# A change to a kernel

A Trainium2 kernel in Tile. Each change is traced through the code before it is run; then its result is given, and at the end why.

## The inputs

From the reference program:

~~~python
D_MODEL = 2048
BATCH = 1
SEQ = 128
DEPTH = 2
DEC_BATCH = 1
DEC_SEQ = 128
PAST_LEN = 128
GRID_W = 64
HEAD_DIM = 128
NA_HEADS = 4
GQA_Q_HEADS = 8
GQA_KV_HEADS = 2
GQA_GROUP = GQA_Q_HEADS // GQA_KV_HEADS
DIFF_HEADS = 4
DIFF_QK_DIM = HEAD_DIM // 2
NA_KH = 8
NA_KW = 16
NA_QC = NA_KW
NA_CB = 2 * NA_KW
Q_BLOCK = 128
D_FF = 4 * D_MODEL
ROPE_THETA = 10000.0
EPS = 1e-6
N_MOD = 6
NEG_BIG = -1e30
NA_W = NA_HEADS * HEAD_DIM
GQA_QW = GQA_Q_HEADS * HEAD_DIM
GQA_KVW = GQA_KV_HEADS * HEAD_DIM
DIFF_W = DIFF_HEADS * HEAD_DIM
D_IN = 3 * NA_W + GQA_QW + 2 * GQA_KVW + 3 * DIFF_W
D_MIX = NA_W + GQA_QW + DIFF_W
IN_SPLITS = (NA_W, 2 * NA_W, 3 * NA_W,
             3 * NA_W + GQA_QW,
             3 * NA_W + GQA_QW + GQA_KVW,
             3 * NA_W + GQA_QW + 2 * GQA_KVW,
             3 * NA_W + GQA_QW + 2 * GQA_KVW + DIFF_W,
             3 * NA_W + GQA_QW + 2 * GQA_KVW + 2 * DIFF_W)
kernel_name = "hybrid_diffusion_prefix_trunk_step"
~~~

The reference program's inputs, by name, type and shape:

~~~text
x_prompt: float32 [1, 128, 2048]
x_sample: float32 [1, 128, 2048]
c: float32 [1, 2048]
cache_na_k: float32 [1, 2, 128, 4, 128]
cache_na_v: float32 [1, 2, 128, 4, 128]
cache_gqa_k: float32 [1, 2, 128, 2, 128]
cache_gqa_v: float32 [1, 2, 128, 2, 128]
cache_diff_k: float32 [1, 2, 128, 4, 128]
cache_diff_v: float32 [1, 2, 128, 4, 128]
c_ctx: float32 [2048]
w_ada: float32 [2, 2048, 12288]
b_ada: float32 [2, 12288]
norm_g: float32 [2, 4, 2048]
w_in: float32 [2, 2048, 4608]
w_out: float32 [2, 2048, 2048]
na_rpb: float32 [2, 4, 15, 31]
gqa_q_g: float32 [2, 128]
gqa_k_g: float32 [2, 128]
diff_lam: float32 [2, 4, 64]
diff_g: float32 [2, 128]
w_up: float32 [2, 2048, 8192]
w_down: float32 [2, 8192, 2048]
~~~

## The kernel

This version passes the check below. Parts that the changes do not touch are left out, as marked.

~~~python
import math
from contextlib import ExitStack
import numpy as np
import concourse.bass as bass
import concourse.tile as tile
from concourse import mybir
from concourse._compat import with_exitstack
F32 = mybir.dt.float32
F32R = mybir.dt.float32r
BF16 = mybir.dt.bfloat16
AF = mybir.ActivationFunctionType
ALU = mybir.AluOpType
AX = mybir.AxisListType
PSUM = bass.MemoryType.PSUM
DRAM = bass.MemoryType.DRAM
L = 2
D = 2048
P = 128
KT = D // P
EPS = 1e-6
NEG = -1e30
NRAW = 5
NW = 3
NTMP = 3
NB = 4
NB0, TAIL = 0, 3
DV0, DV1, NDV = 10, 112, 3
NACC = 4
N3, N2 = 8, 16
C_ID, C_SEL, C_GC, C_GS, C_DC, C_DS, C_MK, C_LO, C_SV, C_END = 0, 128, 160, 288, 416, 480, 544, 608, 609, 865
def _consts():
    c = np.zeros((P, C_END), np.float32)
    c[:, C_ID:C_ID + P] = np.eye(P, dtype=np.float32)
    for g in range(4):
        for v in range(2):
            c[32 * g + v, C_SEL + v] = c[32 * g + v, C_SEL + 2 + v] = 1.0
            for r in (v, 2 + v):
                c[32 * g + r, C_SV + P * v:C_SV + P * (v + 1)] = 1.0
            c[32 * g + 2 + v, C_LO] = -1.0
    t = np.arange(P)
    for half, co, so in ((32, C_GC, C_GS), (16, C_DC, C_DS)):
        inv = (np.float32(10000.0) ** (-np.arange(half, dtype=np.float32) / np.float32(half))).astype(np.float32)
        for ab, pos in enumerate((t // 64, t % 64)):
            ang = (pos.astype(np.float32)[:, None] * inv[None, :]).astype(np.float32)
            cs, sn = np.cos(ang).astype(np.float32), np.sin(ang).astype(np.float32)
            o = 2 * half * ab
            c[:, co + o:co + o + half] = cs
            c[:, co + o + half:co + o + 2 * half] = cs
            c[:, so + o:so + o + half] = -sn
            c[:, so + o + half:so + o + 2 * half] = sn
    qc = (t % 64)[:, None]
    kc = np.arange(64)[None, :]
    ws = np.clip(qc - 8, 0, 48)
    c[:, C_MK:C_MK + 64] = np.where((kc >= ws) & (kc < ws + 16), np.float32(0.0), np.float32(NEG))
    return c
@with_exitstack
def trunk(ctx: ExitStack, tc: tile.TileContext, I, O):
    nc = tc.nc
    pe, act, dve, pool = nc.tensor, nc.scalar, nc.vector, nc.gpsimd
    const = ctx.enter_context(tc.tile_pool(name="const", bufs=1))
    wp = ctx.enter_context(tc.tile_pool(name="wp", bufs=1))
    sp = ctx.enter_context(tc.tile_pool(name="sp", bufs=1))
    ps = ctx.enter_context(tc.tile_pool(name="ps", bufs=1, space=PSUM))
    dp = ctx.enter_context(tc.tile_pool(name="dp", bufs=1, space=DRAM))
    def sb(shape, tag, bufs=1, dt=F32):
        return sp.tile(shape, dt, tag=tag, bufs=bufs, name=tag)
    def psm():
        return ps.tile([P, 512], F32, tag="m", bufs=7 - NACC, name="m")
    cs = const.tile([P, C_SV], F32, name="cs")
    ident = cs[:, C_ID:C_ID + P]
    sv = const.tile([P, 2 * P], F32R, name="sv")
    x = [None, None]
    xd = [I["xp"], I["xs"]]
    sT = const.tile([P, KT, 32], F32, name="sT")
    baT = const.tile([P, L, 96], F32, name="baT")
    ngT = const.tile([P, L, 4, KT], F32, name="ngT")
    hf = const.tile([P, 8], F32, name="hf")
    mods = [[const.tile([P, KT, 2], F32, name=f"mod{l}_{i}") for i in range(4)] for l in range(L)]
    biasB = const.tile([P, 4, P], F32, name="biasB")
    bcs = const.tile([P, 3, P], F32, name="bcs")
    lam = const.tile([P, 1], F32, name="lam")
    ssA = [const.tile([P, 2, 4], F32, name=f"ssA{i}") for i in range(2)]
    st1 = const.tile([P, 8], F32, name="st1")
    def rstd(out, ss, n, width):
        dve.tensor_scalar(out, ss, 1.0 / n, EPS, ALU.mult, ALU.add)
        pool.tensor_tensor(out, out, hf[:, 0:width], ALU.pow)
    def tr(out, in_):
        pe.transpose(out, in_, ident)
    def startup():
# ... lines 90 to 92 left out
        svf = sb([P, 512], "tmp", NTMP)
# ... lines 94 to 102 left out
    def ada_mm(l, sec, blk, kq, raw):
        if kq == 0:
            ada_live["ps"] = ps.tile([P, 512], F32, tag="ada", bufs=1, name="ada")
        pa = ada_live["ps"]
        for g in range(4):
            pe.matmul(pa[32 * g:32 * g + 32, :], sT[:, 4 * kq + g, :], raw[:, g * 512:(g + 1) * 512],
                      start=(kq == 0), stop=(kq == 3), tile_position=(0, 32 * g))
        if kq == 3:
            pt = sb([P, 512], "pt")
            act.activation(pt, pa, AF.Copy)
            fast.append(ada_post(l, sec, blk, pt))
    gcs = {}
    def ada_post(l, sec, blk, pt):
        if sec in (2, 5):
            w = 0 if sec == 2 else 1
            if blk == 0:
                gb = sb([P, 512], "gb")
                gg = sb([P, 512], "gg")
                nc.sync.dma_start(gb, I["gb"][l, w])
                nc.sync.dma_start(gg, I["gg"][l, w])
                gcs[(l, w)] = (sb([P, 512], "gc", dt=F32R), gb, gg)
            gc, gb, gg = gcs[(l, w)]
            yield
            m = psm()
            r = slice(32 * blk, 32 * blk + 32)
            pe.matmul(m[r, :], cs[:, C_SEL:C_SEL + 32], pt, start=True, stop=True, tile_position=(0, 32 * blk))
            yield
            t, h = sb([P, 512], "tmp", NTMP), sb([P, 512], "tmp", NTMP, F32R)
            dve.tensor_tensor(t[r, :], m[r, :], gb[r, :], ALU.add)
            dve.tensor_tensor(t[r, :], t[r, :], gg[r, :], ALU.mult)
            act.activation(h[r, :], t[r, :], AF.Copy)
            dve.scalar_tensor_tensor(gc[r, :], h[r, :].bitcast(F32), cs[r, C_LO:C_LO + 1], t[r, :], ALU.mult, ALU.add)
        else:
            yield
            m = psm()
            for j in range(4):
                tr(m[:, j * P:(j + 1) * P], pt[:, j * P:(j + 1) * P])
            yield
            red = st1[:, 0:8].rearrange("p (j v) -> p j v", v=2)
            dve.tensor_reduce(red, m.rearrange("p (j g c) -> p j c g", g=4, c=32)[:, :, 0:2, :], AX.X, ALU.add)
            mod_fin(l, sec, blk, red)
    def mod_fin(l, sec, blk, red):
        w = 0 if sec < 3 else 1
        is_sc = sec in (1, 4)
        dst = mods[l][2 * w + (0 if is_sc else 1)]
        k0 = 4 * blk
        for v in range(2):
            b = baT[:, l, 16 * sec + k0:16 * sec + k0 + 4]
            o = dst[:, k0:k0 + 4, v]
            if is_sc:
                dve.scalar_tensor_tensor(o, red[:, :, v], 1.0, b, ALU.add, ALU.add)
                dve.tensor_tensor(o, o, ngT[:, l, 2 * w, k0:k0 + 4], ALU.mult)
            else:
                dve.tensor_tensor(o, red[:, :, v], b, ALU.add)
    sB = [None, None]
    dv_live = {}
    def load_sb():
        for v in range(2):
            sB[v] = sb([P, D], "stg", 4)
            nc.sync.dma_start(sB[v], I["crow"][v:v + 1, :].to_broadcast([P, D]))
        for v in range(2):
            act.activation(sB[v], sB[v], AF.Silu)
    def dv_mul(l, sec, blk, j, raw, release):
        if j == 0:
            dv_live["a"] = sb([P, 4, 2, 2], "aacc", 2)
        a = dv_live["a"]
        for v in range(2):
            for h in range(2):
                c = slice(h * 1024, (h + 1) * 1024)
                o = raw[:, c] if v else sb([P, 1024], "tmp", NTMP, BF16)
                dve.scalar_tensor_tensor(o, raw[:, c], 1.0, sB[v][:, c], ALU.mult, ALU.mult,
                                         accum_out=a[:, j, v, h:h + 1])
                if v and h:
                    release()
                yield
        if j == 3:
            red = st1[:, 0:8].rearrange("p (j v) -> p j v", v=2)
            dve.tensor_reduce(red, a, AX.X, ALU.add)
            if sec in (2, 5):
                yield from gate_fin(l, sec, blk, red)
            else:
                mod_fin(l, sec, blk, red)
    def gate_fin(l, sec, blk, red):
        w = 0 if sec == 2 else 1
        gt = sb([P, 4, 32], "ck")
        dve.memset(gt, 0.0)
        k0 = 4 * blk
        for v in range(2):
            dve.tensor_tensor(gt[:, :, v], red[:, :, v], baT[:, l, 16 * sec + k0:16 * sec + k0 + 4], ALU.add)
            dve.tensor_tensor(gt[:, :, v], gt[:, :, v], ngT[:, l, 2 * w + 1, k0:k0 + 4], ALU.mult)
        dve.tensor_copy(gt[:, :, 2:4], gt[:, :, 0:2])
        if blk == 0:
            gcs[(l, w)] = (sb([P, 512], "gc", dt=F32R),)
        gc = gcs[(l, w)][0]
        yield
        m = psm()
        r = slice(32 * blk, 32 * blk + 32)
        for j in range(4):
            pe.matmul(m[r, j * P:(j + 1) * P], gt[:, j, :], ident, start=True, stop=True,
                      tile_position=(0, 32 * blk))
        yield
        h = sb([P, 512], "tmp", NTMP, F32R)
        act.activation(h[r, :], m[r, :], AF.Copy)
        dve.scalar_tensor_tensor(gc[r, :], h[r, :].bitcast(F32), cs[r, C_LO:C_LO + 1], m[r, :], ALU.mult, ALU.add)
    XT = [None] * 4
    xr = [None, None]
    nt = [None]
    def new_xt():
        for f in range(4):
            XT[f] = sb([P, 4, 2, 256], f"XT{f}", dt=F32R)
    def make_xt(l, w, f):
        scl, sh = mods[l][2 * w], mods[l][2 * w + 1]
        c = slice(512 * f, 512 * f + 512)
        for s in range(2):
            r = xr[s][:, s:s + 1]
            xn, t = nt[0][:, 2 * s], nt[0][:, 2 * s + 1]
            if s == 0:
                dve.tensor_scalar(xn, x[s][:, c], r, None, ALU.mult)
            else:
                act.activation(xn, x[s][:, c], AF.Copy, scale=r)
            m = psm()
            for j in range(4):
                k = 4 * f + j
                tr(m[:, j * P:(j + 1) * P], xn[:, j * P:(j + 1) * P])
            step = 2 if f == 0 else 4
            for j in range(4):
                k = 4 * f + j
                jc = slice(j * P, (j + 1) * P)
                if s == 0:
                    dve.tensor_scalar(t[:, jc], m[:, jc], scl[:, k, s:s + 1], sh[:, k, s:s + 1], ALU.mult, ALU.add)
                else:
                    act.activation(t[:, jc], m[:, jc], AF.Identity, bias=sh[:, k, s:s + 1], scale=scl[:, k, s:s + 1])
                if (j + 1) % step == 0:
                    j0 = j + 1 - step
                    tv = t[:, j0 * P:(j + 1) * P].rearrange("p (j q) -> p j q", j=step)
                    hi = XT[f][:, j0:j + 1, 0, s * P:(s + 1) * P]
                    act.activation(hi, tv, AF.Copy)
                    dve.tensor_tensor(XT[f][:, j0:j + 1, 1, s * P:(s + 1) * P], tv, hi.bitcast(F32), ALU.subtract)
    def pre_norm_first():
        nt[0] = sb([P, 4, 512], "big", 5)
        for s in range(2):
            x[s] = sb([P, D], "big", 5)
            nc.sync.dma_start(x[s], xd[s])
        for s in range(2):
            r = st2()
            ss2 = st2()
            for n in range(4):
                j = sb([P, 512], "tmp", NTMP)
                act.activation(j, x[s][:, 512 * n:512 * n + 512], AF.Square, accum_out=ss2[:, n:n + 1])
            dve.tensor_reduce(r[:, s:s + 1], ss2[:, 0:4], AX.X, ALU.add)
            rstd(r[:, s:s + 1], r[:, s:s + 1], D, 1)
            xr[s] = r
    def st2():
        return sb([P, 8], "st2", 8)
    def gate_bc(l, w, s, n):
        m = psm()
        gc = gcs[(l, w)][0]
        r = slice(32 * n, 32 * n + 32)
        pe.matmul(m, sv[r, P * s:P * (s + 1)], gc[r, :], start=True, stop=True,
                  tile_position=(32 * n, 0))
        return m
    def store_x():
        for s in range(2):
            xd[s] = dp.tile([P, D], F32, tag="xd", bufs=4, name="xd")
            nc.sync.dma_start(xd[s], x[s])
    def load_x():
        for s in range(2):
            x[s] = sb([P, D], "stg", 4)
            nc.sync.dma_start(x[s], xd[s])
    def residual(rows, ss, last):
        if not last:
            nt[0] = sb([P, 4, 512], "big", 5)
        for s in range(2):
            r = st2()
            dve.tensor_reduce(r[:, 0:1], ss[:, s, :], AX.X, ALU.add)
            rstd(r[:, 0:1], r[:, 0:1], D, 1)
            ss2 = st2()
            for n in range(4):
                c = slice(n * 512, (n + 1) * 512)
                dve.scalar_tensor_tensor(x[s][:, c], rows[s][:, c], r[:, 0:1], x[s][:, c], ALU.mult, ALU.add)
                if last:
                    nc.sync.dma_start(O["yp" if s == 0 else "ys"][:, c], x[s][:, c])
                else:
                    act.activation(rows[s][:, c], x[s][:, c], AF.Square, accum_out=ss2[:, n:n + 1])
            if not last:
                xr[s] = st2()
                dve.tensor_reduce(xr[s][:, s:s + 1], ss2[:, 0:4], AX.X, ALU.add)
                rstd(xr[s][:, s:s + 1], xr[s][:, s:s + 1], D, 1)
    class Group:
        def __init__(self, ntile, nk, lhs, done, seg=None):
            self.n, self.nk, self.lhs, self.done = ntile, nk, lhs, done
            self.seg = nk if seg is None else seg
            self.acc = None
            self.cnt = 0
        def run(self, steps):
            if self.acc is None:
                self.acc = [[ps.tile([P, 512], F32, tag="acc", bufs=NACC, name="acc") for _ in range(self.n)]
                            for _ in range(2)]
            q, i0 = divmod(self.cnt, self.seg)
            end = i0 + len(steps) == self.seg
            for s in range(2):
                for n in range(self.n):
                    a = self.acc[s][n]
                    for i, (kt, wh, wl) in enumerate(steps):
                        first, last = i0 + i == 0, i0 + i == self.seg - 1
                        c = slice(n * 512, (n + 1) * 512)
                        xh, xl = self.lhs(kt, s, 0), self.lhs(kt, s, 1)
                        pe.matmul(a, xh, wh[:, c], start=first, stop=False)
                        pe.matmul(a, xh, wl[:, c], start=False, stop=False)
                        pe.matmul(a, xl, wh[:, c], start=False, stop=last)
                    if end:
                        self.done(s, n, a, q)
            self.cnt += len(steps)
            if end:
                self.acc = None
        def left(self):
            return self.seg - self.cnt % self.seg
    class UpGroup:
        def __init__(self, done):
            self.done = done
            self.acc = None
            self.cnt = 0
        n = 1
        def run(self, steps):
            if self.acc is None:
                self.acc = [ps.tile([P, 512], F32, tag="acc", bufs=NACC, name="acc") for _ in range(2)]
            end = self.cnt + len(steps) == KT
            for f in range(4):
                a = self.acc[f // 2][:, f % 2 * 256:f % 2 * 256 + 256]
                c = slice(f * P, (f + 1) * P)
                for i, (kt, wh, wl) in enumerate(steps):
                    first = f % 2 == 0 and self.cnt + i == 0
                    last = f % 2 == 1 and self.cnt + i == KT - 1
                    xh, xl = XT[kt // 4][:, kt % 4, 0, :], XT[kt // 4][:, kt % 4, 1, :]
                    pe.matmul(a, wh[:, c], xh, start=first, stop=False)
                    pe.matmul(a, wh[:, c], xl, start=False, stop=False)
                    pe.matmul(a, wl[:, c], xh, start=False, stop=last)
                if end and f % 2:
                    self.done(f // 2, self.acc[f // 2])
            self.cnt += len(steps)
        def left(self):
            return KT - self.cnt
    def lhs_of(tiles, base=0):
        def f(kt, s, p):
            k = kt - base
            return tiles[k // 4][:, k % 4, p, s * P:(s + 1) * P]
# ... lines 349 to 353 left out
        t = sb([P, 512], "tmp", NTMP)
        u = sb([P, 512], "tmp", NTMP)
# ... lines 356 to 368 left out
            j = sb([P, 512], "tmp", NTMP)
# ... lines 370 to 386 left out
        act.activation(dst, mv, AF.Copy, scale=1.0 if scale is None else scale)
    def load_cache(nm, l, w):
        t = sb([P, 512], "ck" if nm.endswith("k") else "cv")
# ... lines 390 to 399 left out
        wk = sb([P, 2, 4, 256], "big", 5)
# ... lines 401 to 453 left out
        ck = load_cache("c_gqa_k", l, 256)
        cv = load_cache("c_gqa_v", l, 256)
# ... lines 456 to 483 left out
        ck = load_cache("c_na_k", l, 512)
        cv = load_cache("c_na_v", l, 512)
# ... lines 486 to 509 left out
    def diff(l, stq, stkv, oT):
        ck = load_cache("c_diff_k", l, 512)
        cv = load_cache("c_diff_v", l, 512)
# ... lines 513 to 526 left out
        for s in range(2):
# ... lines 528 to 531 left out
            wk = sb([P, 2, 4, 256], "big", 5)
# ... lines 533 to 585 left out
            o = sb([P, 512], "tmp", NTMP)
# ... lines 587 to 590 left out
            o = sb([P, 512], "tmp", NTMP)
# ... lines 592 to 596 left out
            for h in range(4):
                tr(m[:, h * P:(h + 1) * P], o[:, h * P:(h + 1) * P])
            yield
            split_out(oT[3], s, m)
    def layer_consts(l):
        li = 0.8 - 0.6 * math.exp(-0.3 * l)
        for i, nm in enumerate(("qg", "kg", "dg")):
            nc.sync.dma_start(bcs[:, i, :], I[nm][l:l + 1, :].to_broadcast([P, P]))
        dve.tensor_scalar(bcs[:, 2, :], bcs[:, 2, :], 1.0 - li, None, ALU.mult)
        tg = ("big", 5) if l == 0 else ("stg", 4)
        lf = sb([P, 512], *tg)
        nc.sync.dma_start(lf[:, 0:256], I["lam"][l:l + 1, :].to_broadcast([P, 256]))
        lv = lf[:, 0:256].rearrange("p (a b d) -> p a b d", a=2, b=2)
        pv = lf[:, 256:384].rearrange("p (a d) -> p a d", a=2)
        dve.tensor_tensor(pv, lv[:, :, 0, :], lv[:, :, 1, :], ALU.mult)
        r = st2()
        dve.tensor_reduce(r[:, 0:2], pv, AX.X, ALU.add)
        act.activation(r[:, 0:2], r[:, 0:2], AF.Exp)
        dve.tensor_tensor(lam, r[:, 0:1], r[:, 1:2], ALU.subtract)
        dve.tensor_scalar(lam, lam, li, None, ALU.add)
        rz = lf[0:12, 384:511]
        dve.memset(rz, 0.0)
        nc.sync.dma_start(rz[:, 48:79], I["rpb"][l])
        sc = dp.tile([12, 64, 127], F32, tag="rpbz", bufs=1, name="rpbz")
        nc.sync.dma_start(sc, rz.unsqueeze(1).to_broadcast([12, 64, 127]))
        for rq in range(2):
            for rk in range(2):
                row = rk - rq + 1
                b0 = sc[row:row + 1, 0, 63:127]
                src = bass.AP(tensor=b0.tensor, offset=b0.offset, ap=[[126, 64], [3 * 64 * 127, 4], [1, 64]])
                nc.sync.dma_start(biasB[rq * 64:(rq + 1) * 64, :, rk * 64:(rk + 1) * 64], src)
        bv = biasB.rearrange("p h (r c) -> p (h r) c", r=2)
        dve.tensor_tensor(bv, bv, cs[:, C_MK:C_MK + 64].unsqueeze(1).to_broadcast([P, 8, 64]), ALU.add)
    items = []
    fast, slow, dvq = [], [], []
    def step_list(lst, n):
        for _ in range(n):
            if not lst:
                return
            try:
                next(lst[0])
            except StopIteration:
                lst.pop(0)
    def drain(g):
        while g in slow or g in fast:
            step_list(fast, 1)
            step_list(slow, 1)
    def call(fn):
        items.append(("call", fn))
    def ada_items(l, secblks):
        return [("ada", I["w_ada"][l, sec * 4 + blk, kq], (l, sec, blk, kq)) for sec, blk in secblks for kq in range(4)]
    def dv_items(l, w):
        blocks = modblocks(0) + modblocks(1) + gateblocks(1)
        return [("dv", I["w_adaT"][blocks.index(b), j], (l, *b, j)) for b in w for j in range(4)]
    def modblocks(w):
        return [(3 * w + i, f) for f in range(4) for i in range(2)]
    def gateblocks(w):
        return [(3 * w + 2, b) for b in range(4)]
    def ahead(ada):
        held = []
        def load():
            for i, it in enumerate(ada):
                t = sb([P, 2048], f"XT{i}")
                nc.sync.dma_start(t, it[1])
                held.append(t)
        def use():
            for t, it in zip(held, ada):
                ada_mm(*it[2], t)
                step_list(fast, 1)
        return load, use
    def weave(trunk_items, fill, tail=0):
        nf = len(fill) - tail
        nt = sum(1 for i in trunk_items if i[0] == "t")
        t = used = 0
        for it in trunk_items:
            items.append(it)
            if it[0] == "t":
                t += 1
                while used < nf and used * nt < t * nf:
                    items.append(fill[used])
                    used += 1
        items.extend(fill[used:])
    def tchunks(src, base, n, grp, kts_of, pre=None):
        out = []
        for c in range(n):
            kts = kts_of(c)
            h = len(kts) // 2
            out.append(("t", src[base + c], grp, (kts[:h], kts[h:]), pre if pre is None else pre(kts)))
        return out
    for l in range(L):
        S = {}
        def stg_done(key, ntile, after=None, S=S, nseg=4 if l == 0 else 1):
            def f(s, n, a, q):
                if key not in S:
                    S[key] = sb([P, 2, ntile, 512], "stg", 4)
                o = S[key][:, s, n, :]
                if q == 0:
                    act.activation(o, a, AF.Copy)
                else:
                    dve.tensor_tensor(o, o, a, ALU.add)
                if s == 1 and n == ntile - 1 and q == nseg - 1 and after is not None:
                    after()
            return f
# ... lines 700 to 713 left out
        wi = I["w_in"][l]
        call(new_xt)
        call(begin)
        after = {"34": None, "56": start_gqa, "78": start_diff, "01": None}
        gr = [Group(2, KT, xl, stg_done(key, 2, after[key]), 4 if l == 0 else None) for key in after]
        cG = [tchunks(wi, 8 * i, 8, g, k2) for i, g in enumerate(gr)]
        g2 = Group(1, KT, xl, stg_done("2", 1, start_na, nseg=1))
        c2 = tchunks(wi, 32, 4, g2, k4)
        mb = modblocks(1)[NDV + 1:] if l else modblocks(1)
        fill = ada_items(l, gateblocks(0) + mb)
        if l == 0:
            items.insert(0, ("call", startup))
            a0 = ada_items(l, [(0, 0), (1, 0)])
            items.extend(a0[:3])
            call(pre_norm_first)
            items.extend(a0[3:])
            for f in range(4):
                call(lambda f=f: (drain_fast(), make_xt(0, 0, f)))
                ch = [c for cg in cG for c in cg[2 * f:2 * f + 2]]
                if f == 1:
                    call(lambda l=l: layer_consts(l))
                if f < 3:
                    weave(ch, ada_items(l, [(0, f + 1), (1, f + 1)]))
                else:
                    weave(ch, fill[:N3])
            weave(c2, fill[N3:N2])
            rest, fill = [], fill[N2:]
        else:
            for f in range(4):
                call(lambda f=f: make_xt(1, 0, f))
            cG[0].insert(3, ("call", store_x))
            rest = [c for cg in cG for c in cg] + c2
        def o_lhs(S=S):
            return lambda kt, s, p: S["oT"][kt // 4][:, kt % 4, p, s * P:(s + 1) * P]
        def need(kts, S=S):
            g = "g_na" if kts[0] < 4 else ("g_gqa" if kts[0] < 12 else "g_diff")
            return lambda: drain(S[g])
        def wout_done(nh, S=S, l=l):
            def f(s, n, a, _):
                drain_fast()
                if "rows" not in S:
                    S["rows"] = [sb([P, D], "stg", 4) for _ in range(2)]
                nt = 2 * nh + n
                c = slice(nt * 512, (nt + 1) * 512)
                j = sb([P, 512], "tmp", NTMP)
                act.activation(j, a, AF.Square, accum_out=ssA[0][:, s, nt:nt + 1])
                m = gate_bc(l, 0, s, nt)
                act.activation(S["rows"][s][:, c], a, AF.Copy)
                dve.tensor_tensor(S["rows"][s][:, c], S["rows"][s][:, c], m, ALU.mult)
                if (nt, s) == (1, 1):
                    load_x()
            return f
        ko = lambda c: [(2 * c + 4) % KT, (2 * c + 5) % KT]
        pre, fill = fill[-4:], fill[:-4]
        load, use = ahead(pre)
        for nh in range(2):
            rest += tchunks(I["w_out"][l], 8 * nh, 8, Group(2, KT, o_lhs(), wout_done(nh)), ko, need)
            if nh == 0:
                rest.append(("call", load))
        weave(rest, fill, TAIL)
        def after_attn(S=S, l=l, use=use):
            use()
            drain_fast()
            new_xt()
            residual(S["rows"], ssA[0], False)
        call(after_attn)
        for f in range(4):
            call(lambda f=f, l=l: make_xt(l, 1, f))
        fill = ada_items(l, gateblocks(1))
        if l + 1 < L:
            items.extend(fill[:NB0])
            fill = fill[NB0:]
        M = {"a": [None] * 16}
        def up_done(g, M=M):
            def f(i, a):
                if i == 0:
                    M["a"][g] = sb([P, 4, 2, 256], "big", 5, F32R)
                A = M["a"][g]
                t = sb([P, 512], "tmp", NTMP)
                act.activation(t, a, AF.Relu)
                act.activation(t, t, AF.Square)
                hi = A[:, 2 * i:2 * i + 2, 0, :]
                tv = t.rearrange("p (f q) -> p f q", f=2)
                act.activation(hi, tv, AF.Copy)
                dve.tensor_tensor(A[:, 2 * i:2 * i + 2, 1, :], tv, hi.bitcast(F32), ALU.subtract)
            return f
        def down_done(q, nh, M=M, l=l):
            def f(s, n, a, _):
                if "rows" not in M:
                    M["rows"] = [sb([P, D], "stg", 4) for _ in range(2)]
                nt = 2 * nh + n
                c = slice(nt * 512, (nt + 1) * 512)
                rw = M["rows"][s]
                if q == 0:
                    act.activation(rw[:, c], a, AF.Copy)
                else:
                    dve.tensor_tensor(rw[:, c], rw[:, c], a, ALU.add)
                if (q, nt, s) == (3, 1, 1):
                    load_x()
                if q == 3:
                    drain_fast()
                    j = sb([P, 512], "tmp", NTMP)
                    act.activation(j, rw[:, c], AF.Square, accum_out=ssA[1][:, s, nt:nt + 1])
                    m = gate_bc(l, 1, s, nt)
                    dve.tensor_tensor(rw[:, c], rw[:, c], m, ALU.mult)
            return f
        if l + 1 < L:
            load, use = ahead(ada_items(1, modblocks(1)[NDV:NDV + 1]))
        rest = []
        for q in range(4):
            for g in range(4):
                rest += tchunks(I["w_up"][l], 4 * (4 * q + g), 4, UpGroup(up_done(4 * q + g)), k4)
                if q == g == 0:
                    rest.insert(3, ("call", store_x))
            for nh in range(2):
                al = lambda kt, s, p, M=M, q=q: M["a"][4 * q + kt // 4][:, kt % 4, p, s * P:(s + 1) * P]
                rest += tchunks(I["w_down"][l], 16 * q + 8 * nh, 8, Group(2, KT, al, down_done(q, nh)), k2)
            if q == 3 and l + 1 < L:
                rest.insert(-8, ("call", load))
        if l + 1 < L:
            dv = dv_items(l + 1, modblocks(0) + modblocks(1)[:NDV])
            n, d = len(fill), len(dv)
            fill = [x for i in range(d) for x in dv[i:i + 1] + fill[i * n // d:(i + 1) * n // d]]
            rest.insert(DV0 - 4, ("call", load_sb))
            weave(rest[:DV0], [])
            weave(rest[DV0:DV1], fill)
            call(lambda: drain_dv())
            call(lambda l=l: layer_consts(l + 1))
            items.extend(rest[DV1:])
        else:
            rest.insert(DV0 - 4, ("call", load_sb))
            weave(rest[:DV0], [])
            weave(rest[DV0:DV1], dv_items(l, gateblocks(1)))
            call(lambda: drain_dv())
            items.extend(rest[DV1:])
        def after_mlp(M=M, l=l, use=use):
            if l + 1 < L:
                use()
            drain_fast()
            residual(M["rows"], ssA[1], l == L - 1)
        call(after_mlp)
    def drain_dv():
        while dvq:
            step_list(dvq, 1)
    def drain_fast():
        while fast:
            step_list(fast, 1)
    chunks = [it for it in items if it[0] != "call"]
    raws = {}
    state = {"dma": 0, "live": 0, "split": 0}
    subs = [(i, j) for i, it in enumerate(chunks) if it[0] == "t" for j in range(2)]
    sub_no = {}
    for k, v in enumerate(subs):
        sub_no[v] = k
    splits = {}
    def issue():
        while state["dma"] < len(chunks) and state["live"] < NRAW:
            i = state["dma"]
            r = wp.tile([P, 2048], F32, tag="raw", bufs=NRAW, name="raw")
            nc.sync.dma_start(r, chunks[i][1])
            raws[i] = r
            state["dma"] += 1
            state["live"] += 1
    def split_to(k):
        while state["split"] <= min(k, len(subs) - 1):
# ... lines 879 to 882 left out
            wh = wp.tile([P, 1024], F32R, tag="wh", bufs=NW, name="wh")
            wl = wp.tile([P, 1024], F32R, tag="wl", bufs=NW, name="wl")
# ... lines 885 to 893 left out
    for it in items:
# ... lines 895 to 898 left out
        if it[0] == "ada":
            l, sec, blk, kq = it[2]
            r = raws.pop(ci)
            ada_mm(l, sec, blk, kq, r)
            state["live"] -= 1
            issue()
            step_list(fast, 1)
        elif it[0] == "dv":
            def release():
                state["live"] -= 1
                issue()
            dvq.append(dv_mul(*it[2], raws.pop(ci), release))
        else:
            if it[4] is not None:
                it[4]()
            g, ksub = it[2], it[3]
            w = 512 * g.n
            whole = g.left() == 2 * len(ksub[0])
            steps = []
            for j in range(2):
                split_to(sub_no[(ci, j)] + NW - 1)
                wh, wl = splits.pop((ci, j))
                steps += [(kt, wh[:, i * w:(i + 1) * w], wl[:, i * w:(i + 1) * w]) for i, kt in enumerate(ksub[j])]
                if not whole:
                    g.run(steps)
                    steps = []
                elif j == 1:
                    g.run(steps)
                step_list(fast, 1)
                step_list(slow, 2)
                step_list(dvq, 1 + (len(dvq) > 1))
        ci += 1
    drain_fast()
def _f(a):
    return np.ascontiguousarray(a)
def _layout(v):
    g = {}
    g["consts"] = _consts()
    g["xp"] = _f(v["x_prompt"].reshape(P, D))
    g["xs"] = _f(v["x_sample"].reshape(P, D))
    g["cT"] = _f(np.stack([v["c_ctx"].reshape(KT, P).T, v["c"].reshape(KT, P).T], 1))
    ba, ng = v["b_ada"], v["norm_g"]
    g["baT"] = _f(ba.reshape(L, 96, P).transpose(2, 0, 1))
    g["ngT"] = _f(ng.reshape(L, 4, KT, P).transpose(3, 0, 1, 2))
    gb = np.zeros((L, 2, 4, 32, 512), np.float32)
    gg = np.zeros((L, 2, 4, 32, 512), np.float32)
    for w in range(2):
        for r in range(4):
            gb[:, w, :, r] = ba.reshape(L, 6, 4, 512)[:, 2 + 3 * w]
            gg[:, w, :, r] = ng.reshape(L, 4, 4, 512)[:, 1 + 2 * w]
    g["gb"], g["gg"] = gb.reshape(L, 2, P, 512), gg.reshape(L, 2, P, 512)
    g["qg"], g["kg"], g["dg"] = _f(v["gqa_q_g"]), _f(v["gqa_k_g"]), _f(v["diff_g"])
    g["lam"] = _f(v["diff_lam"].reshape(L, 256))
    g["rpb"] = _f(v["na_rpb"][:, :, 6:9, :].reshape(L, 12, 31))
    for a, b in (("c_na_k", "cache_na_k"), ("c_na_v", "cache_na_v"), ("c_gqa_k", "cache_gqa_k"),
                 ("c_gqa_v", "cache_gqa_v"), ("c_diff_k", "cache_diff_k"), ("c_diff_v", "cache_diff_v")):
        g[a] = _f(v[b].reshape(L, P, -1))
    def tiles(w, kt):
        l, k, n = w.shape
        return w.reshape(l, k // (P * kt), kt, P, n).transpose(0, 1, 3, 2, 4).reshape(l, k // (P * kt), P, kt * n)
    wa = v["w_ada"].reshape(L, 4, 4, P, 24, 512).transpose(0, 4, 1, 3, 2, 5)
    g["w_ada"] = _f(wa.reshape(L, 24, 4, P, 2048))
    wt = v["w_ada"][1].reshape(D, 2, 3, 4, 4, P).transpose(1, 3, 2, 4, 5, 0)
    g["w_adaT"] = _f(np.concatenate([wt[:, :, :2].reshape(16, 4, P, D), wt[1, :, 2].reshape(4, 4, P, D)]))
    g["crow"] = _f(np.stack([v["c_ctx"].reshape(D), v["c"].reshape(D)]))
    wi = v["w_in"]
    g["w_in"] = _f(np.concatenate(
        [tiles(wi[:, :, o:o + 1024], 2) for o in (1536, 2560, 3584, 0)] + [tiles(wi[:, :, 1024:1536], 4)], 1))
    wo = np.concatenate([v["w_out"][:, 512:], v["w_out"][:, :512]], 1)
    g["w_out"] = _f(np.concatenate([tiles(wo[:, :, o:o + 1024], 2) for o in (0, 1024)], 1))
    g["w_up"] = _f(np.concatenate([tiles(v["w_up"][:, :, o:o + 512], 4) for o in range(0, 8192, 512)], 1))
    g["w_down"] = _f(np.concatenate(
        [tiles(v["w_down"][:, k:k + 2048, o:o + 1024], 2) for k in range(0, 8192, 2048) for o in (0, 1024)], 1))
    return g
_OUTS = {"yp": (P, D), "ys": (P, D), "nk": (L, P, 512), "nv": (L, P, 512), "gk": (L, P, 256), "gv": (L, P, 256),
         "dk": (L, P, 512), "dv": (L, P, 512)}
def build(tc, I, O):
    trunk(tc, I, O)
def kernel(**inputs):
    import concourse.bacc as bacc
    from concourse.bass_utils import run_bass_kernel_spmd
    nc = bacc.Bacc("TRN2", target_bir_lowering=False, num_devices=1)
    arrays = {k + "_in": a for k, a in _layout({k: np.asarray(a) for k, a in inputs.items()}).items()}
    I = {k[:-3]: nc.dram_tensor(k, a.shape, mybir.dt.from_np(a.dtype), kind="ExternalInput").ap()
         for k, a in arrays.items()}
    O = {k: nc.dram_tensor(k + "_out", s, F32, kind="ExternalOutput").ap() for k, s in _OUTS.items()}
    with tile.TileContext(nc) as tc:
        build(tc, I, O)
    r = run_bass_kernel_spmd(nc, [arrays], core_ids=[0]).results[0]
    o = {k: r[k + "_out"] for k in _OUTS}
    kv = [o[k].reshape(1, L, P, -1, 128) for k in ("nk", "nv", "gk", "gv", "dk", "dv")]
    return (o["yp"].reshape(1, P, D), o["ys"].reshape(1, P, D)) + tuple(kv)
~~~

## The check

Each version is built for the chip and then run in the instruction-level simulator with its race detector on. The run must end, and the outputs must be finite and agree with the reference within bounds. A version can fail by a data race, a semaphore race, a deadlock, NaN or inf, wrong values, a read of memory that it has not written, or a refusal by the build. The simulator fills memory that was never written with NaN and refuses most reads of bytes that still belong to an earlier tile. Tile gives a tile its slot at its first write; tiles of one tag take their slots in the order in which the code first writes them, while other ready work may be reordered; a deadlock over slots is found when the kernel is built.

## Change 1, to the kernel above

~~~diff
--- before.py
+++ after.py
@@ -7,7 +7,7 @@
 from concourse._compat import with_exitstack
 F32 = mybir.dt.float32
 F32R = mybir.dt.float32r
-BF16 = mybir.dt.bfloat16
+FP8 = mybir.dt.float8e5
 AF = mybir.ActivationFunctionType
 ALU = mybir.AluOpType
 AX = mybir.AxisListType
@@ -23,17 +23,19 @@
 NW = 3
 NTMP = 3
 NB = 4
-NB0, TAIL = 0, 3
-DV0, DV1, NDV = 10, 112, 3
 NACC = 4
-N3, N2 = 8, 16
-C_ID, C_SEL, C_GC, C_GS, C_DC, C_DS, C_MK, C_LO, C_SV, C_END = 0, 128, 160, 288, 416, 480, 544, 608, 609, 865
+TAIL = 4
+G_A, G_M = [(2, b) for b in range(4)], [(5, b) for b in range(4)]
+M_A = [(i, f) for f in range(4) for i in range(2)]
+M_M = [(3 + i, f) for f in range(4) for i in range(2)]
+DV_BLOCKS = [G_A + M_M[:2] + G_M, M_A + M_M[:4] + G_A[:3] + G_M]
+PE_BLOCKS = [M_A + M_M[2:], M_M[4:] + G_A[3:]]
+C_ID, C_GC, C_GS, C_DC, C_DS, C_MK, C_LO, C_SV, C_END = 0, 128, 256, 384, 448, 512, 576, 577, 833
 def _consts():
     c = np.zeros((P, C_END), np.float32)
     c[:, C_ID:C_ID + P] = np.eye(P, dtype=np.float32)
     for g in range(4):
         for v in range(2):
-            c[32 * g + v, C_SEL + v] = c[32 * g + v, C_SEL + 2 + v] = 1.0
             for r in (v, 2 + v):
                 c[32 * g + r, C_SV + P * v:C_SV + P * (v + 1)] = 1.0
             c[32 * g + 2 + v, C_LO] = -1.0
@@ -112,34 +114,18 @@
             act.activation(pt, pa, AF.Copy)
             fast.append(ada_post(l, sec, blk, pt))
     gcs = {}
+    made = set()
     def ada_post(l, sec, blk, pt):
+        yield
+        m = psm()
+        for j in range(4):
+            tr(m[:, j * P:(j + 1) * P], pt[:, j * P:(j + 1) * P])
+        yield
+        red = st1[:, 0:8].rearrange("p (j v) -> p j v", v=2)
+        dve.tensor_reduce(red, m.rearrange("p (j g c) -> p j c g", g=4, c=32)[:, :, 0:2, :], AX.X, ALU.add)
         if sec in (2, 5):
-            w = 0 if sec == 2 else 1
-            if blk == 0:
-                gb = sb([P, 512], "gb")
-                gg = sb([P, 512], "gg")
-                nc.sync.dma_start(gb, I["gb"][l, w])
-                nc.sync.dma_start(gg, I["gg"][l, w])
-                gcs[(l, w)] = (sb([P, 512], "gc", dt=F32R), gb, gg)
-            gc, gb, gg = gcs[(l, w)]
-            yield
-            m = psm()
-            r = slice(32 * blk, 32 * blk + 32)
-            pe.matmul(m[r, :], cs[:, C_SEL:C_SEL + 32], pt, start=True, stop=True, tile_position=(0, 32 * blk))
-            yield
-            t, h = sb([P, 512], "tmp", NTMP), sb([P, 512], "tmp", NTMP, F32R)
-            dve.tensor_tensor(t[r, :], m[r, :], gb[r, :], ALU.add)
-            dve.tensor_tensor(t[r, :], t[r, :], gg[r, :], ALU.mult)
-            act.activation(h[r, :], t[r, :], AF.Copy)
-            dve.scalar_tensor_tensor(gc[r, :], h[r, :].bitcast(F32), cs[r, C_LO:C_LO + 1], t[r, :], ALU.mult, ALU.add)
+            yield from gate_fin(l, sec, blk, red)
         else:
-            yield
-            m = psm()
-            for j in range(4):
-                tr(m[:, j * P:(j + 1) * P], pt[:, j * P:(j + 1) * P])
-            yield
-            red = st1[:, 0:8].rearrange("p (j v) -> p j v", v=2)
-            dve.tensor_reduce(red, m.rearrange("p (j g c) -> p j c g", g=4, c=32)[:, :, 0:2, :], AX.X, ALU.add)
             mod_fin(l, sec, blk, red)
     def mod_fin(l, sec, blk, red):
         w = 0 if sec < 3 else 1
@@ -154,46 +140,41 @@
                 dve.tensor_tensor(o, o, ngT[:, l, 2 * w, k0:k0 + 4], ALU.mult)
             else:
                 dve.tensor_tensor(o, red[:, :, v], b, ALU.add)
-    sB = [None, None]
+    sB = [const.tile([P, D], F32, name=f"sB{v}") for v in range(2)]
     dv_live = {}
     def load_sb():
         for v in range(2):
-            sB[v] = sb([P, D], "stg", 4)
             nc.sync.dma_start(sB[v], I["crow"][v:v + 1, :].to_broadcast([P, D]))
         for v in range(2):
             act.activation(sB[v], sB[v], AF.Silu)
     def dv_mul(l, sec, blk, j, raw, release):
         if j == 0:
-            dv_live["a"] = sb([P, 4, 2, 2], "aacc", 2)
-        a = dv_live["a"]
+            dv_live[l, sec, blk] = sb([P, 4, 2], "aacc", 3)
+        a = dv_live[l, sec, blk]
         for v in range(2):
-            for h in range(2):
-                c = slice(h * 1024, (h + 1) * 1024)
-                o = raw[:, c] if v else sb([P, 1024], "tmp", NTMP, BF16)
-                dve.scalar_tensor_tensor(o, raw[:, c], 1.0, sB[v][:, c], ALU.mult, ALU.mult,
-                                         accum_out=a[:, j, v, h:h + 1])
-                if v and h:
-                    release()
-                yield
+            o = raw if v else sb([P, D], "junk", 1, FP8)
+            dve.scalar_tensor_tensor(o, raw, 1.0, sB[v], ALU.mult, ALU.mult, accum_out=a[:, j, v:v + 1],
+                                     saturate=None if v else False)
+            if v:
+                release()
+            yield
         if j == 3:
-            red = st1[:, 0:8].rearrange("p (j v) -> p j v", v=2)
-            dve.tensor_reduce(red, a, AX.X, ALU.add)
             if sec in (2, 5):
-                yield from gate_fin(l, sec, blk, red)
+                yield from gate_fin(l, sec, blk, a)
             else:
-                mod_fin(l, sec, blk, red)
+                mod_fin(l, sec, blk, a)
     def gate_fin(l, sec, blk, red):
         w = 0 if sec == 2 else 1
-        gt = sb([P, 4, 32], "ck")
+        gt = sb([P, 4, 32], "gt")
         dve.memset(gt, 0.0)
         k0 = 4 * blk
         for v in range(2):
             dve.tensor_tensor(gt[:, :, v], red[:, :, v], baT[:, l, 16 * sec + k0:16 * sec + k0 + 4], ALU.add)
             dve.tensor_tensor(gt[:, :, v], gt[:, :, v], ngT[:, l, 2 * w + 1, k0:k0 + 4], ALU.mult)
         dve.tensor_copy(gt[:, :, 2:4], gt[:, :, 0:2])
-        if blk == 0:
-            gcs[(l, w)] = (sb([P, 512], "gc", dt=F32R),)
-        gc = gcs[(l, w)][0]
+        if (l, w) not in gcs:
+            gcs[(l, w)] = sb([P, 512], "gc", dt=F32R)
+        gc = gcs[(l, w)]
         yield
         m = psm()
         r = slice(32 * blk, 32 * blk + 32)
@@ -204,6 +185,7 @@
         h = sb([P, 512], "tmp", NTMP, F32R)
         act.activation(h[r, :], m[r, :], AF.Copy)
         dve.scalar_tensor_tensor(gc[r, :], h[r, :].bitcast(F32), cs[r, C_LO:C_LO + 1], m[r, :], ALU.mult, ALU.add)
+        made.add((l, w, blk))
     XT = [None] * 4
     xr = [None, None]
     nt = [None]
@@ -256,7 +238,8 @@
         return sb([P, 8], "st2", 8)
     def gate_bc(l, w, s, n):
         m = psm()
-        gc = gcs[(l, w)][0]
+        gc = gcs[(l, w)]
+        assert (l, w, n) in made
         r = slice(32 * n, 32 * n + 32)
         pe.matmul(m, sv[r, P * s:P * (s + 1)], gc[r, :], start=True, stop=True,
                   tile_position=(32 * n, 0))
@@ -603,8 +586,7 @@
         for i, nm in enumerate(("qg", "kg", "dg")):
             nc.sync.dma_start(bcs[:, i, :], I[nm][l:l + 1, :].to_broadcast([P, P]))
         dve.tensor_scalar(bcs[:, 2, :], bcs[:, 2, :], 1.0 - li, None, ALU.mult)
-        tg = ("big", 5) if l == 0 else ("stg", 4)
-        lf = sb([P, 512], *tg)
+        lf = sb([P, 512], "cv")
         nc.sync.dma_start(lf[:, 0:256], I["lam"][l:l + 1, :].to_broadcast([P, 256]))
         lv = lf[:, 0:256].rearrange("p (a b d) -> p a b d", a=2, b=2)
         pv = lf[:, 256:384].rearrange("p (a d) -> p a d", a=2)
@@ -643,15 +625,10 @@
             step_list(slow, 1)
     def call(fn):
         items.append(("call", fn))
-    def ada_items(l, secblks):
-        return [("ada", I["w_ada"][l, sec * 4 + blk, kq], (l, sec, blk, kq)) for sec, blk in secblks for kq in range(4)]
-    def dv_items(l, w):
-        blocks = modblocks(0) + modblocks(1) + gateblocks(1)
-        return [("dv", I["w_adaT"][blocks.index(b), j], (l, *b, j)) for b in w for j in range(4)]
-    def modblocks(w):
-        return [(3 * w + i, f) for f in range(4) for i in range(2)]
-    def gateblocks(w):
-        return [(3 * w + 2, b) for b in range(4)]
+    def ada_items(l, blocks):
+        return [("ada", I["w_ada"][_pe_no(l, b), kq], (l, *b, kq)) for b in blocks for kq in range(4)]
+    def dv_items(l, blocks):
+        return [("dv", I["w_adaT"][_dv_no(l, b), j], (l, *b, j)) for b in blocks for j in range(4)]
     def ahead(ada):
         held = []
         def load():
@@ -664,18 +641,22 @@
                 ada_mm(*it[2], t)
                 step_list(fast, 1)
         return load, use
-    def weave(trunk_items, fill, tail=0):
-        nf = len(fill) - tail
+    def weave(trunk_items, fill, dv=(), tail=0):
         nt = sum(1 for i in trunk_items if i[0] == "t")
-        t = used = 0
+        nf = (len(fill) - tail) // 2 * 2
+        t = used = done = 0
         for it in trunk_items:
             items.append(it)
             if it[0] == "t":
                 t += 1
-                while used < nf and used * nt < t * nf:
-                    items.append(fill[used])
-                    used += 1
+                while used < nf and (used + 1) * nt < t * nf:
+                    items.extend(fill[used:used + 2])
+                    used += 2
+                while done < len(dv) and done * nt < t * len(dv):
+                    items.append(dv[done])
+                    done += 1
         items.extend(fill[used:])
+        items.extend(dv[done:])
     def tchunks(src, base, n, grp, kts_of, pre=None):
         out = []
         for c in range(n):
@@ -719,30 +700,35 @@
         cG = [tchunks(wi, 8 * i, 8, g, k2) for i, g in enumerate(gr)]
         g2 = Group(1, KT, xl, stg_done("2", 1, start_na, nseg=1))
         c2 = tchunks(wi, 32, 4, g2, k4)
-        mb = modblocks(1)[NDV + 1:] if l else modblocks(1)
-        fill = ada_items(l, gateblocks(0) + mb)
         if l == 0:
             items.insert(0, ("call", startup))
-            a0 = ada_items(l, [(0, 0), (1, 0)])
+            fill = ada_items(0, M_M[2:])
+            dv = dv_items(0, G_A + M_M[:2])
+            a0 = ada_items(0, M_A[:2])
             items.extend(a0[:3])
             call(pre_norm_first)
             items.extend(a0[3:])
             for f in range(4):
                 call(lambda f=f: (drain_fast(), make_xt(0, 0, f)))
                 ch = [c for cg in cG for c in cg[2 * f:2 * f + 2]]
+                if f == 0:
+                    ch.insert(4, ("call", load_sb))
                 if f == 1:
                     call(lambda l=l: layer_consts(l))
                 if f < 3:
-                    weave(ch, ada_items(l, [(0, f + 1), (1, f + 1)]))
+                    weave(ch, ada_items(0, M_A[2 * f + 2:2 * f + 4]), dv[:3] if f else ())
+                    dv = dv[3:] if f else dv
                 else:
-                    weave(ch, fill[:N3])
-            weave(c2, fill[N3:N2])
-            rest, fill = [], fill[N2:]
+                    weave(ch, fill[:4], dv[:6])
+            weave(c2, fill[4:6], dv[6:10])
+            rest, fill, dv = [], fill[6:], dv[10:]
         else:
             for f in range(4):
                 call(lambda f=f: make_xt(1, 0, f))
             cG[0].insert(3, ("call", store_x))
             rest = [c for cg in cG for c in cg] + c2
+            fill = ada_items(1, G_A[3:] + M_M[5:])
+            dv = dv_items(1, G_A[:3])
         def o_lhs(S=S):
             return lambda kt, s, p: S["oT"][kt // 4][:, kt % 4, p, s * P:(s + 1) * P]
         def need(kts, S=S):
@@ -770,19 +756,19 @@
             rest += tchunks(I["w_out"][l], 8 * nh, 8, Group(2, KT, o_lhs(), wout_done(nh)), ko, need)
             if nh == 0:
                 rest.append(("call", load))
-        weave(rest, fill, TAIL)
+        cut = 8 if l == 0 else 40
+        nf = (len(fill) - TAIL) * cut // len(rest) // 2 * 2
+        weave(rest[:cut], fill[:nf], dv)
+        weave(rest[cut:], fill[nf:], tail=TAIL)
         def after_attn(S=S, l=l, use=use):
             use()
+            drain_dv()
             drain_fast()
             new_xt()
             residual(S["rows"], ssA[0], False)
         call(after_attn)
         for f in range(4):
             call(lambda f=f, l=l: make_xt(l, 1, f))
-        fill = ada_items(l, gateblocks(1))
-        if l + 1 < L:
-            items.extend(fill[:NB0])
-            fill = fill[NB0:]
         M = {"a": [None] * 16}
         def up_done(g, M=M):
             def f(i, a):
@@ -808,8 +794,6 @@
                     act.activation(rw[:, c], a, AF.Copy)
                 else:
                     dve.tensor_tensor(rw[:, c], rw[:, c], a, ALU.add)
-                if (q, nt, s) == (3, 1, 1):
-                    load_x()
                 if q == 3:
                     drain_fast()
                     j = sb([P, 512], "tmp", NTMP)
@@ -818,34 +802,29 @@
                     dve.tensor_tensor(rw[:, c], rw[:, c], m, ALU.mult)
             return f
         if l + 1 < L:
-            load, use = ahead(ada_items(1, modblocks(1)[NDV:NDV + 1]))
+            load, use = ahead(ada_items(1, M_M[4:5]))
         rest = []
         for q in range(4):
             for g in range(4):
                 rest += tchunks(I["w_up"][l], 4 * (4 * q + g), 4, UpGroup(up_done(4 * q + g)), k4)
-                if q == g == 0:
-                    rest.insert(3, ("call", store_x))
             for nh in range(2):
                 al = lambda kt, s, p, M=M, q=q: M["a"][4 * q + kt // 4][:, kt % 4, p, s * P:(s + 1) * P]
                 rest += tchunks(I["w_down"][l], 16 * q + 8 * nh, 8, Group(2, KT, al, down_done(q, nh)), k2)
             if q == 3 and l + 1 < L:
                 rest.insert(-8, ("call", load))
         if l + 1 < L:
-            dv = dv_items(l + 1, modblocks(0) + modblocks(1)[:NDV])
-            n, d = len(fill), len(dv)
-            fill = [x for i in range(d) for x in dv[i:i + 1] + fill[i * n // d:(i + 1) * n // d]]
-            rest.insert(DV0 - 4, ("call", load_sb))
-            weave(rest[:DV0], [])
-            weave(rest[DV0:DV1], fill)
+            g, m = dv_items(0, G_M), dv_items(1, M_A + M_M[:4])
+            dv = [x for i in range(16) for x in m[3 * i:3 * i + 3] + g[i:i + 1]]
+            weave(rest[:2], [])
+            weave(rest[2:118], [], dv)
             call(lambda: drain_dv())
             call(lambda l=l: layer_consts(l + 1))
-            items.extend(rest[DV1:])
+            items.extend(rest[118:])
         else:
-            rest.insert(DV0 - 4, ("call", load_sb))
-            weave(rest[:DV0], [])
-            weave(rest[DV0:DV1], dv_items(l, gateblocks(1)))
+            weave(rest[:2], [])
+            weave(rest[2:100], [], dv_items(1, G_M))
             call(lambda: drain_dv())
-            items.extend(rest[DV1:])
+            items.extend(rest[100:])
         def after_mlp(M=M, l=l, use=use):
             if l + 1 < L:
                 use()
@@ -860,7 +839,7 @@
             step_list(fast, 1)
     chunks = [it for it in items if it[0] != "call"]
     raws = {}
-    state = {"dma": 0, "live": 0, "split": 0}
+    state = {"dma": 0, "live": 0, "split": 0, "credit": 0.0}
     subs = [(i, j) for i, it in enumerate(chunks) if it[0] == "t" for j in range(2)]
     sub_no = {}
     for k, v in enumerate(subs):
@@ -908,6 +887,8 @@
                 state["live"] -= 1
                 issue()
             dvq.append(dv_mul(*it[2], raws.pop(ci), release))
+            while len(dvq) > 2:
+                step_list(dvq, 1)
         else:
             if it[4] is not None:
                 it[4]()
@@ -926,9 +907,16 @@
                     g.run(steps)
                 step_list(fast, 1)
                 step_list(slow, 2)
-                step_list(dvq, 1 + (len(dvq) > 1))
+                state["credit"] += 0.5 + 0.5 * (len(dvq) > 1)
+                if state["credit"] >= 1.0:
+                    step_list(dvq, 1)
+                    state["credit"] -= 1.0
         ci += 1
     drain_fast()
+def _pe_no(l, b):
+    return PE_BLOCKS[l].index(b) + l * len(PE_BLOCKS[0])
+def _dv_no(l, b):
+    return DV_BLOCKS[l].index(b) + l * len(DV_BLOCKS[0])
 def _f(a):
     return np.ascontiguousarray(a)
 def _layout(v):
@@ -940,13 +928,6 @@
     ba, ng = v["b_ada"], v["norm_g"]
     g["baT"] = _f(ba.reshape(L, 96, P).transpose(2, 0, 1))
     g["ngT"] = _f(ng.reshape(L, 4, KT, P).transpose(3, 0, 1, 2))
-    gb = np.zeros((L, 2, 4, 32, 512), np.float32)
-    gg = np.zeros((L, 2, 4, 32, 512), np.float32)
-    for w in range(2):
-        for r in range(4):
-            gb[:, w, :, r] = ba.reshape(L, 6, 4, 512)[:, 2 + 3 * w]
-            gg[:, w, :, r] = ng.reshape(L, 4, 4, 512)[:, 1 + 2 * w]
-    g["gb"], g["gg"] = gb.reshape(L, 2, P, 512), gg.reshape(L, 2, P, 512)
     g["qg"], g["kg"], g["dg"] = _f(v["gqa_q_g"]), _f(v["gqa_k_g"]), _f(v["diff_g"])
     g["lam"] = _f(v["diff_lam"].reshape(L, 256))
     g["rpb"] = _f(v["na_rpb"][:, :, 6:9, :].reshape(L, 12, 31))
@@ -956,10 +937,10 @@
     def tiles(w, kt):
         l, k, n = w.shape
         return w.reshape(l, k // (P * kt), kt, P, n).transpose(0, 1, 3, 2, 4).reshape(l, k // (P * kt), P, kt * n)
-    wa = v["w_ada"].reshape(L, 4, 4, P, 24, 512).transpose(0, 4, 1, 3, 2, 5)
-    g["w_ada"] = _f(wa.reshape(L, 24, 4, P, 2048))
-    wt = v["w_ada"][1].reshape(D, 2, 3, 4, 4, P).transpose(1, 3, 2, 4, 5, 0)
-    g["w_adaT"] = _f(np.concatenate([wt[:, :, :2].reshape(16, 4, P, D), wt[1, :, 2].reshape(4, 4, P, D)]))
+    wa = v["w_ada"].reshape(L, 4, 4, P, 6, 4, 512).transpose(0, 4, 5, 1, 3, 2, 6)
+    g["w_ada"] = _f(np.stack([wa[l][b].reshape(4, P, 2048) for l in range(L) for b in PE_BLOCKS[l]]))
+    wt = v["w_ada"].reshape(L, D, 6, 4, 4, P).transpose(0, 2, 3, 4, 5, 1)
+    g["w_adaT"] = _f(np.stack([wt[l][b] for l in range(L) for b in DV_BLOCKS[l]]))
     g["crow"] = _f(np.stack([v["c_ctx"].reshape(D), v["c"].reshape(D)]))
     wi = v["w_in"]
     g["w_in"] = _f(np.concatenate(
@@ -977,7 +958,7 @@
 def kernel(**inputs):
     import concourse.bacc as bacc
     from concourse.bass_utils import run_bass_kernel_spmd
-    nc = bacc.Bacc("TRN2", target_bir_lowering=False, num_devices=1)
+    nc = bacc.Bacc("TRN2", target_bir_lowering=False, num_devices=1, dynamic_dma_scratch_size=1024)
     arrays = {k + "_in": a for k, a in _layout({k: np.asarray(a) for k, a in inputs.items()}).items()}
     I = {k[:-3]: nc.dram_tensor(k, a.shape, mybir.dt.from_np(a.dtype), kind="ExternalInput").ap()
          for k, a in arrays.items()}
~~~

### Trace

1. Hunks in order.
- Constants: `C_SEL` is dropped and the columns shift (`C_SV` 609 to 577). `BF16` becomes `FP8`; block lists appear.
- `ada_post`: gate blocks go through transposes and `gate_fin`; tags `gb`, `gg` vanish.
- `sB`: moves from tag `stg` to `const`.
- `dv_mul`: one full-row product per sample, tag `junk`, `aacc` [P,4,2] with 3 slots, keyed by block.
- `gate_fin`: tag `gt` instead of `ck`, `gcs` holds the bare tile, `made` is recorded; `gate_bc` asserts it.
- `layer_consts`: `lf` moves to tag `cv`.
- `weave`: pairs of `fill`, and a second stream `dv`.
- Layer 0 and layer 1 schedules are rewritten; `store_x`/`load_x` leave the MLP.
- `dvq` is capped at 2 and stepped by credit.
- Host layouts of `w_ada`, `w_adaT`; DMA scratch size 1024.

2. Space, in bytes per partition.
- Added: `sB` 2*8192 = 16384, `junk` 2048*1 = 2048, `gt` 4*32*4 = 512.
- Removed: `gb`+`gg` 4096, `cs` 32*4 = 128, `aacc` 2*64 - 3*32 = 32.
- Net: 18944 - 4256 = 14688.
- The Trainium skill gives the DMA descriptor scratch as 16 KiB per partition; 1024 remain, so 15360 are freed if the argument counts bytes per partition. The old layout fitted, and 14688 < 15360. The margin is 672 bytes. Printed DMAs are issued from `nc.sync`, which does not use those descriptor rings.

3. Host arrays.
- `w_ada` is reshaped (l, kq, g, p, sec, blk, c) and transposed to (l, sec, blk, kq, p, g, c). `wa[l][b]` with b = (sec, blk) gives (kq, p, g, c), reshaped to (4, P, 2048). `raw[:, g * 512:...]` against `sT[:, 4 * kq + g, :]` agrees.
- `wt` gives (j, p, d) per block, so column 128 * (4*blk + j) + p of the section lies on partition p; `mod_fin` uses `k0 = 4 * blk`. Agrees.
- Layer 0: PE has `M_A + M_M[2:]`, DVE has `G_A + M_M[:2] + G_M`: all 24 blocks. Layer 1: PE has `M_M[4:] + G_A[3:]`, DVE has `M_A + M_M[:4] + G_A[:3] + G_M`: also 24.

4. `dv_mul` arithmetic. `accum_out=a[:, j, v:v + 1]` covers D = 2048 in one instruction, so `a` replaces the old reduction over h. `red[:, :, v]` is [P,4] in both consumers. All eight columns are written before j == 3 reads them. For v = 1 the product overwrites `raw` in place, after v = 0 has read it. `junk` is never read, and products of a weight and a Silu value lie well inside the e5 range; the accumulator stays fp32. Both SBUF inputs start at partition 0. `saturate=False` is a builder argument whose acceptance no printed line proves.

5. Is `sB` loaded before its first reader? `ch.insert(4, ("call", load_sb))` sits in f = 0; the first `dv[:3]` is woven at f = 1. `sB` is never rewritten, so both layers read the same tiles.

6. Do layer 0's gates exist at `assert (l, w, n) in made`? dv has 24 items: 3 at f=1, 3 at f=2, 6 at f=3, 4 at c2. Those 16 are exactly G_A. `weave(rest[:cut], ...)` adds one per chunk; when the eighth `w_out` chunk calls `wout_done`, 7 more are queued. The cap leaves at most 2 in `dvq`, so at least index 20 is finished, and index 15 carried G_A[3]. The assert holds for nt = 0..3. The eight `M_M[:2]` items end at `drain_dv()` in `after_attn`, before `make_xt(0, 1, 0)`.

7. Layer 1 gates. `rest` has 54 entries, `cut` = 40 (39 t). `fill` is 12 after `pre`, nf = 8*40//54 = 5, rounded to 4: the G_A[3] block. Pairs fall at t = 10 and t = 30. dv items fall at t = 1, 4, 7, 10, 14, 17, 20, 23, 27, 30, 33, 36. The last G_A[2] item gets about one step a chunk and finishes near t = 41; block 2 is needed only at nt = 2, t = 52. G_A[3] is finished near t = 32.

8. Could two `gt` tiles cross, since `gt` has one slot and `gate_fin` yields between `memset` and matmul? G_A[1] ends near t = 28, the PE block holds `gt` around t = 31 to 32, and G_A[2] takes it near t = 39. They do not overlap. In layer 0 and both MLPs only dv makes gates, one generator at a time.

9. `gc` has one slot. (0,0) is last read in `w_out`; (0,1) is first written in the MLP; (1,0) in layer 1's projections; (1,1) in the last MLP. Each earlier reader is emitted first. In the MLPs `drain_dv` falls at rest index 118 and 100, before the chunk ending q = 3, nh = 0 (index 119).

10. `aacc`: in MLP 0 the order is three m, one g, so one m block and one g block are open, with at most one more finishing. Three slots suffice, and the key `[l, sec, blk]` keeps them apart.

11. `stg`: `load_x` in `wout_done` puts x in two of four slots and attention rows in two. `residual` updates x in place; then `M["rows"]` takes the slots of the attention rows. x + rows = 4, with `sB` gone from the tag. Layer 1's `store_x` still precedes its own `load_x`. x is therefore valid in the second `residual`.

12. `lf` in `cv`: layer 0 calls it at f = 1, before any attention can start; layer 1 after attention 0. Its last reader, the DMA to `rpbz`, is emitted inside the same function. No crossing with `load_cache` follows.

13. `pt`, one slot: after kq = 3 one fast step occurs, then the next block's first three items give three more; the transposes are step 2. Pairing does not let a second `pt` precede them.

14. Raw slots, `NRAW` = 5. At f = 3, dv falls at t = 1, 2, 3, 5, 6, 7 and ada pairs at t = 3, 7. At chunk 3, j = 0, the first two dv raws are unreleased (one step a chunk, release at the second); then ada, ada, dv fill the five. The raw of chunk 4 is not yet issued when `split_to(sub_no[(ci, j)] + NW - 1)` looks ahead to it. What happens is in the left-out lines of `split_to`. At chunk 4's own turn the cap leaves two dv raws, so its own raw can be live; a look-ahead that stops short would be harmless. This stays open.

15. `m` has 3 slots. Gates in `dvq` now hold one across a yield while `fast` may hold another and attention its own; `wout_done` drains `fast` before `gate_bc`. Attention's holdings are left out. Printed generators hold at most two together, leaving one.

16. Forecast. Values, layouts, gate order, slot order and space all close on printed lines. The riskiest new access is `gate_bc` reading `gc` rows built by the unhurried DVE queue; `while len(dvq) > 2:` with the item counts, and the assert, close it. Remaining risk is the unseen look-ahead of step 14, the builder's view of the FP8 output, and the `m` slots beside attention. None is a shown failure, so a pass is the likelier result.

Verdict before the run: it passes the check (chance of passing: 66 in 100).

### Result

The version passed the check. It also gave the right result on a Trainium2 chip.

## Why change 1 passed

A near version read memory that it had not written, or went out of bounds:

~~~text
RuntimeError: Attempt to read data for sbuf tensor gc_11159 (id: 1534) accessed memory that's potentially conflicting with
  - gc_5344 (line 68, id: 770)
~~~

From that version to this one:

~~~diff
--- before.py
+++ after.py
@@ -115,4 +115,5 @@
             fast.append(ada_post(l, sec, blk, pt))
     gcs = {}
+    made = set()
     def ada_post(l, sec, blk, pt):
         yield
@@ -185,4 +186,5 @@
         act.activation(h[r, :], m[r, :], AF.Copy)
         dve.scalar_tensor_tensor(gc[r, :], h[r, :].bitcast(F32), cs[r, C_LO:C_LO + 1], m[r, :], ALU.mult, ALU.add)
+        made.add((l, w, blk))
     XT = [None] * 4
     xr = [None, None]
@@ -238,4 +240,5 @@
         m = psm()
         gc = gcs[(l, w)]
+        assert (l, w, n) in made
         r = slice(32 * n, 32 * n + 32)
         pe.matmul(m, sv[r, P * s:P * (s + 1)], gc[r, :], start=True, stop=True,
@@ -754,5 +757,8 @@
             if nh == 0:
                 rest.append(("call", load))
-        weave(rest, fill, dv, TAIL)
+        cut = 8 if l == 0 else 40
+        nf = (len(fill) - TAIL) * cut // len(rest) // 2 * 2
+        weave(rest[:cut], fill[:nf], dv)
+        weave(rest[cut:], fill[nf:], tail=TAIL)
         def after_attn(S=S, l=l, use=use):
             use()
~~~

The easiest break is `gate_bc` in layer 1 reading rows of `gc` before `gate_fin` has written them: the tag has one slot, so unwritten rows still belong to the previous `gc`. What keeps it right is `cut = 8 if l == 0 else 40` with `weave(rest[:cut], fill[:nf], dv)`: 12 dv items over 39 weight chunks put the last at chunk 36. Its five generator steps, about one a chunk, end near chunk 41. Blocks 2 and 3 are read when chunk 52 finishes `w_out`.

The near version spread the same items over all 52 chunks with `weave(rest, fill, dv, TAIL)`. The last G_A[2] item then follows chunk 48, and by the printed credit at most four of its five steps are done by the end of chunk 52; the fifth is left to `drain_dv()` in `after_attn`. Chunk 52 calls `wout_done` and `gate_bc` before that. The message reports `gc_11159` read while bytes belong to `gc_5344`; by this count these are layer 1's attention gate and layer 0's MLP gate, since the diff moves the gates of no other `gc` that follows an earlier one in the slot, and the rows are block 2's. In layer 0 the last G_A item is queued just before `w_out`, and in both versions its steps end before the eighth `w_out` chunk reads the first gates.

The rule comes from the message and the code: a row must be written before the matmul that reads it is emitted. The assert checks this while building.

The trace in hindsight. Step 7 decided it: chunks 36, 41 and 52 recount correctly. Step 16 is false where it says "`while len(dvq) > 2:` with the item counts, and the assert, close it": the near diff leaves that cap alone, and that version failed, so for layer 1 the closing line is the `cut` split of step 7; the assert only detects a miss. The other printed counts tested hold, including 14688 bytes in step 2 and G_A's 16 items in step 6. Steps 14 and 15 rested partly on left-out lines, and step 2 on a guessed meaning of the scratch size. The pass settles those doubts for the build and simulator, with `saturate=False` and the FP8 output; the right chip result covers the values there.

To carry over. When work that fills a one-slot tile row by row is spread over a longer stream of chunks, compute the chunk at which its last generator step ends, and compare it with the chunk whose completion reads the row. A cap on queued generators does not replace that count.
